# A change to a kernel

A Trainium2 kernel in raw Bass. Each change is traced through the code before it is run; then its result is given, and at the end why.

## The inputs

From the reference program:

~~~python
D_MODEL = 2048
BATCH = 1
SEQ = 256
DEPTH = 1
HEAD_DIM = 64
Q_BLOCK = 128
A_GROUPS = ((128, 1), (512, 4), (2048, 16))
A_HEADS_PER_GROUP = 4
A_HEADS = A_HEADS_PER_GROUP * len(A_GROUPS)
B_HEADS = 8
B_KV_HEADS = 2
B_WINDOW = 128
C_HEADS = 12
C_KV_HEADS = 2
CMP_BLOCK = 32
CMP_STRIDE = 16
CMP_HIDDEN = 256
SLC_BLOCK = 64
SLC_TOPK = 16
C_WINDOW = 512
N_BRANCHES = 3
D_FF = 5632
RMS_EPS = 1e-6
NEG_INF = -1e30
A_OUT = A_HEADS_PER_GROUP * HEAD_DIM
B_OUT = B_HEADS * HEAD_DIM
C_OUT = C_HEADS * HEAD_DIM
A_QKV_COLS = 3 * A_HEADS * HEAD_DIM
B_Q_COLS = B_HEADS * HEAD_DIM
B_KV_COLS = 2 * B_KV_HEADS * HEAD_DIM
C_Q_COLS = C_HEADS * HEAD_DIM
C_KV_COLS = 6 * C_KV_HEADS * HEAD_DIM
C_GATE_COLS = 3 * C_HEADS
GATE_COLS = N_BRANCHES * D_MODEL
IN_COLS = A_QKV_COLS + B_Q_COLS + B_KV_COLS + C_Q_COLS + C_KV_COLS + C_GATE_COLS + GATE_COLS
DEPTH_2 = 2
GRID_W = 64
D_MIX = D_MODEL
N_MIXERS = 4
D_GROUP = D_MIX // N_MIXERS
N_NA_HEADS = D_GROUP // HEAD_DIM
def setup_inputs(seed=0):
    out = dict(first_inputs(seed))
    for name, value in second_inputs(seed + 1).items():
        if name != "x":
            out[name + "_2"] = value
    return out
def setup_inputs(seed=0):
    import zlib
    import numpy as np
    out = dict(_drawn_inputs(seed))
    spreads = {}
    factors = {'qk_gain': 3.149,
     'sinks': 8.0,
     'cmp_pos': 8.0,
     'ffn2_norm': 2.83,
     'norm_g_2': 8.0,
     'b_ada_2': 7.006,
     'na_rel_bias_2': 8.0,
     'conv_b_2': 8.0,
     'conv_ln_g_2': 8.0,
     'conv_ln_b_2': 8.0,
     'final_g_2': 5.523}
    for name, (base, spread) in spreads.items():
        noise = np.random.default_rng([zlib.crc32(name.encode()), seed]).standard_normal(out[name].shape)
        drawn = base * np.exp(spread * noise) if base else spread * noise
        out[name] = __import__('jax').numpy.asarray(drawn.astype(out[name].dtype))
    for name, factor in factors.items():
        out[name] = (out[name] * factor).astype(out[name].dtype)
    return out
~~~

## The kernel

This version passes the check below. Parts that the changes do not touch are left out, as marked.

~~~python
from contextlib import ExitStack
from math import prod
import numpy as np
import concourse.bass as bass
from concourse import mybir
F32 = mybir.dt.float32
F32R = mybir.dt.float32r
ALU = mybir.AluOpType
ACT = mybir.ActivationFunctionType
AXX = mybir.AxisListType.X
P = 128
S = 256
TT = S // P
D = 2048
DC = D // P
FF = 5632
FC = FF // P
DH = 64
EPS = 1e-6
W2 = 2 * P
KC = 4
SLAB = KC * W2
RING = 4
SPLIT_FFN, SPLIT_MIX = 4, 3
WN, WK = 512, 2
# ... lines 26 to 32 stand in the diff
PROJ, GATES, BRANCH, OUTG = 18, 24, 24, D // WN
BR_SLABS = 4 + 8 + 16
MIX_SLABS = 4 * PROJ + 4 + 8 + 4 * GATES + BR_SLABS + 8 * OUTG
# ... lines 36 to 49 left out
    for first, groups, ups in ((G_F1, FFN_GROUPS, GU_GROUPS), (G_MIX, MIX_GROUPS, 0), (G_F2, FFN_GROUPS, GU_GROUPS),
                               (G_LAY[0], LAY_GROUPS, 0), (G_LAY[1], LAY_GROUPS, 0)):
# ... lines 52 to 55 left out
ADA_GROUPS, ADA_LOADS = 12, 96
ADA_AT = [18 + m * 230 // ADA_LOADS for m in range(ADA_LOADS)]
PCOLS = (15, *range(15), 16, 17)
# ... lines 59 to 63 left out
NORMED = {1: (0, 2, 0), 2: (2, 2, 0), 3: (4, 2, 0), 4: (6, 2, 1), 5: (8, 2, 1), 6: (10, 2, 1),
          10: (12, 2, 2), 11: (14, 2, 2), 12: (16, 1, 3), 13: (17, 2, 4), 14: (19, 2, 4), 15: (21, 2, 4),
          16: (23, 1, 5), 17: (24, 1, 5)}
# ... lines 67 to 73 stand in the diff
def slopes(n):
    return [float(v) for v in np.float32(2.0) ** (np.float32(-8.0) * np.arange(1, n + 1, dtype=np.float32) / np.float32(n))]
SL_A, SL_B, SL_C = slopes(12), slopes(8), slopes(12)
CONST, _at = {}, 0
for _name, _w in (("ident", P), ("ones", P), ("blocks", P), ("eps", 1),
                  ("dist", 5 * S), ("cdist", 2 * NCMP), ("cmask", 2 * NCMP),
                  ("cos", S), ("sin", S), ("rot", P), ("dpos", 2 * S), ("dneg", 2 * S),
                  ("dft", 2 * P), ("dcos", 2 * S), ("dsin", 2 * S), ("wmask", DH)):
    CONST[_name] = (_at, _at + _w)
    _at += _w
CONST_COLS = _at
# ... lines 85 to 88 left out
BASE_END, MIX_END = CONST["eps"][1], CONST["cmask"][1]
def constant_table():
# ... lines 91 to 101 left out
    def tiles(keep, dist=d):
        m = np.where(keep, dist, NEG)
        return m[P:, :]
    put("dist", np.concatenate([tiles((d >= 0) & (d <= 128)), tiles((d >= 0) & (d % 4 == 0)),
                                tiles((d >= 0) & (d % 16 == 0)), tiles((d >= 0) & (d <= 127)),
                                tiles(d >= 0)], axis=1))
# ... lines 108 to 110 left out
    half = DH // 2
# ... lines 112 to 116 left out
    for m in range(P):
        first = m % DH < half
# ... lines 119 to 129 left out
    col = p % DH
    start = np.clip(col - 8, 0, DH - 16)
    kc = np.arange(DH)
# ... lines 133 to 146 left out
PARAMS = _at
SCR = 2 * SLAB
AT = 2 * SLAB
# ... lines 150 to 156 stand in the diff
CTMP = CHID + 4 * 2 * NCMP
# ... lines 158 to 168 stand in the diff
CT = LG + 16 * S
UPAD = CT + 8 * S
UW = S + TAPS - 1
CY = UPAD + 4 * UW
NB = CY + 4 * S
LSQ = NB + 48 * DH
LT1, LT2 = LSQ + 1024, LSQ + 2048
LEB = LT2 + 1024
LPT = LEB + 2048
# ... lines 178 to 184 stand in the diff
MSP = GT + 16 * S
# ... lines 186 to 192 stand in the diff
    def mark(self, *key):
        key = key[0] if len(key) == 1 else key
        self.n += 1
        self.marks[key] = self.n
        return self.handle, 1
    def after(self, *key):
        key = key[0] if len(key) == 1 else key
        return self.handle, self.marks[key] if self.final else 1
def build(nc, a, out, const, marks, final):
    ctx = ExitStack()
    with ctx:
# ... lines 204 to 227 left out
        sinks = sb("sinks_b", [P, 8])
        logit = sb("logit_b", [P, 4, 8])
        negmax = sb("negmax", [P, 2, 6])
        den = sb("den", [P, 2, 6])
        rden = sb("rden", [P, 2, 6])
        gn = sb("gn", [P, TT, 36])
        kc = sb("kc", [P, NCMP])
        vc = sb("vc", [P, 2, DH])
# ... lines 236 to 246 left out
        osp = over("heads_split", [P, 12, 2, S], F32R, u_at + OSP)
        msp = over("merged_split", [P, 2, DC, S], F32R, u_at + MSP)
        ps = ctx.enter_context(nc.psum_tensor("ps", [P, 8, 512], F32))
        def u(start, *shape):
            v = U[0:shape[0], start:start + prod(shape[1:])]
            if len(shape) == 3:
                v = v.rearrange("p (a b) -> p a b", a=shape[1])
            if len(shape) == 4:
                v = v.rearrange("p (a b c) -> p a b c", a=shape[1], b=shape[2])
            return v
        def cst(name, rows=P):
            lo, hi = CONST[name]
            if hi <= BASE_END:
                return base[0:rows, lo:hi]
            at = DIST + lo - BASE_END if hi <= MIX_END else LATE_AT + lo - MIX_END
            return U[0:rows, at:at + hi - lo]
        def pcol(name, j=0, n=1):
            return par[:, PCOL[name] + j:PCOL[name] + j + n]
        ident, ones, blocks, eps = cst("ident"), cst("ones"), cst("blocks"), cst("eps")
        lnx = u(LNX, P, S)
        lgt, w2 = u(LGT, P, 3, 32), u(W2C, P, 2, 2, DH)
        y = u(SCR, P, TT, D)
# ... lines 269 to 277 stand in the diff
        nbias = u(NB, P, 8, 6, DH)
        def shifted(b):
            return u(LSQ + 1024 * (b % 2), P, 4, S)
# ... lines 281 to 294 left out
        h_ready, turned, squared, mean_done, root_done, rstd_ready, scaled, rounded = (signal(n) for n in (
# ... lines 296 to 298 left out
        pe_out = signal("small_products")
        pool_out = signal("masked_bias")
        act_out = signal("act_results")
        vec_out = signal("vector_results")
        part_done = signal("branch_part")
        scores, biased, expd, probs = (signal(n) for n in ("scores", "biased", "exponentials", "probs"))
        ptr, ptc, pv, o_out = (signal(n) for n in ("probs_transposed", "probs_copied", "values_summed", "heads_out"))
# ... lines 306 to 309 left out
        def stage_view(n, chunks, cols):
            return stage[:, n % RING, 0:chunks * cols].rearrange("p (c w) -> p c w", c=chunks)
        def quarters(w, col, split=True, k0=0, k1=DC // KC):
# ... lines 313 to 325 left out
        def wide_slabs(w, col, k0=0, k1=DC // WK):
# ... lines 327 to 336 left out
        def stream():
            ffn_slabs(a["ffn1_w_gu"][0], a["ffn1_w_down"][0])
            w_in = a["w_in"][0]
            for p in range(PROJ):
                col = PCOLS[p]
# ... lines 342 to 347 left out
                if CMP_P0 <= p < CMP_P0 + CMP_STEPS:
                    kv, half = divmod(p - CMP_P0, 2)
# ... lines 350 to 391 left out
        nth, nth_pool, nth_vec, slot, before, _user, _k = {}, {}, {}, {}, {}, {}, 0
# ... lines 393 to 421 left out
        def slab_part(n, which, width=SLAB):
            return (ws if in_wide_ring(n) else narrow_ws)[:, slot[n], which, 0:width]
        def size(n):
            return sum(prod(dst.shape[1:]) * dst.shape[0] for dst, _ in slabs[n]) // P
# ... lines 426 to 428 left out
            return ps[:, 2 * PAIR[g]:2 * PAIR[g] + 2, :]
        def gate_acc(f):
            return 1 - PAIR[(G_F1, G_F2)[f]]
# ... lines 432 to 499 stand in the diff
        rowbuf = u(4096, P, len(PARAM_TILES), P)
        def param_rows(t, r0, src):
            n, w = src.shape
            return rowbuf[r0:r0 + n, t, 0:w], src
        by_rows = lambda ap: ap.rearrange("(r c) -> r c", c=P)
        PAR_LOADS = [param_rows(1, 0, by_rows(a["mix_norm"][0])), param_rows(1, 16, by_rows(a["ffn2_norm"][0]))]
        PAR_LOADS += [param_rows(1, 32 + 16 * kv, a["cmp_pos"][0, kv].rearrange("(c e) d -> c (e d)", e=2)) for kv in range(2)]
# ... lines 507 to 523 left out
        def _(sp):
            def load(n):
                if n >= RING:
                    sp.wait_ge(*released(n - RING))
                for dst, src in slabs[n]:
                    sp.dma_start(dst, src).then_inc(slab_in[n % RING], 16)
            def load_ada(f, m):
                at = ADA_LOADS * f + m
# ... lines 532 to 550 left out
            for b in range(4):
                cols = slice(b * WN, (b + 1) * WN)
# ... lines 553 to 578 left out
            def store(T, k, done):
                cols = slice(k * (D // 2), (k + 1) * (D // 2))
# ... lines 581 to 620 left out
        def _(pe):
            mm = nc.tensor.matmul
            def transpose(dst, src):
                n = src.shape[0]
                return nc.tensor.transpose(dst, src, ident[0:n, 0:n])
# ... lines 626 to 742 left out
            def turn_act(f, j):
                at = GU_GROUPS * f + j
# ... lines 745 to 813 left out
            def proj_lag(p):
                if p in NORMED:
# ... lines 816 to 819 left out
                    mm(ps[:, 5, 0:n * S], blocks, u(SQ + (p % 2) * 512, P, n * S), start=True, stop=True).then_inc(*pe_out.mark("pstat", p))
                if p in VALUES:
                    n = VALUES[p][1]
                    pe.wait_ge(evacuated, G_MIX + p + 1)
                    prev = max([q for q in VALUES if q < p], default=None)
                    if prev is not None:
                        pe.wait_ge(*act_out.after("vn", prev))
# ... lines 827 to 830 left out
                    last.then_inc(*pe_out.mark("vt", p))
            hid = u(CHID, P, 4, 2, NCMP)
            def compression(p):
                if CMP_P0 <= p < CMP_P0 + CMP_STEPS:
                    kv, half = divmod(p - CMP_P0, 2)
                    if p == CMP_P0:
                        pe.wait_ge(*vec_out.after("cblk"))
                    for q in range(2):
                        n = proj_at(p) + 4 + q
# ... lines 840 to 852 stand in the diff
                    pe.wait_ge(mix_in, MIXC)
                    for g in range(2):
                        for hc in range(2):
                            mm(ps[g * DH:(g + 1) * DH, 6, 64:64 + NCMP], w2[:, 0, hc, :], hid[:, hc, g, :], start=hc == 0, stop=hc == 1)
                    for g in range(2):
                        for hc in range(2):
                            last = mm(ps[0:NCMP, 6, 128 + g * DH:128 + (g + 1) * DH], hid[:, 2 + hc, g, :], w2[:, 1, hc, :],
                                      start=hc == 0, stop=hc == 1)
                    last.then_inc(*pe_out.mark("kcvc"))
                if p == CMP_P0 + CMP_STEPS + 3:
                    pe.wait_ge(*act_out.after("kcsq"))
                    mm(ps[:, 4, 0:NCMP], blocks, kcs[:, 0, :], start=True, stop=True).then_inc(*pe_out.mark("kcstat"))
            first_product(G_MIX, S_MIX, 1)
            pe.wait_ge(*vec_out.after("rdiag"))
            mm(ps[:, 5, 0:S], ones, u(LN, P, S), start=True, stop=True).then_inc(*pe_out.mark("rstd_b"))
# ... lines 868 to 874 left out
            def scores_of(un):
                key, segs = un["key"], un["segs"]
# ... lines 877 to 900 stand in the diff
                for i, T in enumerate((1, 0)):
                    for j in range(2):
                        last = mm(ps[:, 4 + j, i * S:(i + 1) * S], lq[rows_of(j), c, T * P:(T + 1) * P], lq[rows_of(j), 4 + c, :],
                                  start=True, stop=True)
                last.then_inc(*scores.mark("na", l, c))
            def na_transposes(l, hh):
# ... lines 907 to 909 left out
                for T in range(TT):
                    for kb in range(TT):
                        at = (1 - T) * S + kb * P
                        last = transpose(ps[:, 1, (2 * T + kb) * P:(2 * T + kb + 1) * P], na_e[:, hh % 2, at:at + P])
                last.then_inc(*ptr.mark("na", l, hh))
            def na_values(l, c):
                pe.wait_ge(*ptc.after("na", l, 2 * c + 1))
                if c:
                    pe.wait_ge(*o_out.after("na", l, c - 1))
                for T in range(TT):
                    for kb in range(TT):
                        for j in range(2):
                            at = (2 * T + kb) * P
                            last = mm(ps[rows_of(j), 3, T * P:(T + 1) * P], lv[:, kb, c, rows_of(j)], na_pt[j][:, at:at + P],
                                      start=kb == 0, stop=kb == TT - 1)
                last.then_inc(*pv.mark("na", l, c))
            def ret_scores(l, c):
# ... lines 927 to 931 left out
                last.then_inc(*scores.mark("ret", l, c))
# ... lines 933 to 940 left out
            first = units_mix()
# ... lines 942 to 967 left out
            def heads(c):
# ... lines 969 to 1123 left out
        def _(act):
            fn = nc.scalar.activation
            def chained(ins, *key):
                ins.then_inc(*act_out.mark(*key))
                act.wait_ge(*act_out.after(*key))
# ... lines 1129 to 1171 left out
            def gain_h(r, b, gain, shift):
# ... lines 1173 to 1175 left out
                for c in range(4):
                    m = 4 * b + c
                    last = fn(shifted(b)[:, c, :], turn_bank(r, b, c // 2)[:, c % 2, :], ACT.Identity, scale=gain[:, m:m + 1],
                              bias=shift[:, m:m + 1])
# ... lines 1180 to 1238 left out
            for p in range(PROJ + 1):
                round_upto(proj_at(p + 1) + 2)
                if p < PROJ and p in NORMED:
# ... lines 1242 to 1244 left out
                    if back:
                        act.wait_ge(*pe_out.after("pstat", back[-1]))
                    fn(u(SQ + (p % 2) * 512, P, n, S), qk[:, c0:c0 + n, :], ACT.Square).then_inc(*act_out.mark("psq", p))
                q = p - 1
                round_upto(proj_at(p + 1) + 3)
                if q in NORMED:
                    n = NORMED[q][1]
                    act.wait_ge(*pe_out.after("pstat", q))
                    back = [r for r in NORMED if r < q and (r - q) % 2 == 0]
                    if q == 10:
                        act.wait_ge(*pe_out.after("kcstat"))
                        fn(kcs[:, 1, :], ps[:, 4, 0:NCMP], ACT.Ln, bias=eps, scale=1.0 / DH).then_inc(*act_out.mark("kcln"))
                    chained(fn(u(LN + (q % 2) * 512, P, n * S), ps[:, 5, 0:n * S], ACT.Ln, bias=eps, scale=1.0 / DH), "pln", q)
                    if back:
                        act.wait_ge(*vec_out.after("qk", back[-1]))
                    fn(u(RS + (q % 2) * 512, P, n * S), u(LN + (q % 2) * 512, P, n * S), ACT.Exp, scale=-0.5).then_inc(*act_out.mark("prs", q))
                    if q == 10:
                        fn(kcs[:, 2, :], kcs[:, 1, :], ACT.Exp, scale=-0.5).then_inc(*act_out.mark("kcrs"))
                if q in VALUES:
                    v0, n = VALUES[q]
                    act.wait_ge(*pe_out.after("vt", q))
                    act.wait_ge(*rstd_ready.after(1))
                    turned_v = ps[:, 7, 0:n * S].rearrange("p (c t d) -> p c t d", c=n, t=TT)
                    for T in range(TT):
                        last = fn(vn[:, T, v0:v0 + n, :], turned_v[:, :, T, :], ACT.Identity, scale=rstd[:, 1, T:T + 1])
# ... lines 1270 to 1279 stand in the diff
                    fn(kcs[:, 0, :], ps[:, 6, 64:64 + NCMP], ACT.Square).then_inc(*act_out.mark("kcsq"))
# ... lines 1281 to 1309 stand in the diff
                if step == 1:
                    act.wait_ge(*pe_out.after("gn"))
                    for T in range(TT):
                        last = fn(gn[:, T, :], ps[:, 7, 36 * T:36 * T + 36], ACT.Tanh, scale=half_rstd[:, T:T + 1])
                    last.then_inc(*act_out.mark("gn"))
                if step > 0:
                    p = step - 1
                    act.wait_ge(evacuated, gg + 1 + p + 1)
                    fn(merged[:, 2 * p:2 * p + 2, :], merged[:, 2 * p:2 * p + 2, :], ACT.Tanh, scale=0.5).then_inc(*act_out.mark("gate", p))
                if step < len(first):
                    round_upto(n + 3)
                    exps(first[step])
                    round_upto(n + 4)
                if step > 0:
# ... lines 1324 to 1330 stand in the diff
            n += 12
            for p in range(8):
                round_upto(n + 2 * p + 4)
                act.wait_ge(*vec_out.after("merged", 2, p))
                fn(msp[:, 0, 2 * p:2 * p + 2, :], merged[:, 2 * p:2 * p + 2, :], ACT.Identity, scale=0.5).then_inc(*rounded.mark("merged", p))
# ... lines 1336 to 1342 left out
            for l in range(2):
# ... lines 1344 to 1352 left out
                for p in range(PIECE + 1):
# ... lines 1354 to 1361 left out
                    if 10 <= p < 18:
                        hh, e = p - 10, p % 2
                        act.wait_ge(*biased.after("na", l, hh))
                        for i in range(TT):
                            cols = na_e[:, e, i * S:(i + 1) * S]
# ... lines 1367 to 1435 left out
            for k in range(2):
                cols = slice(k * (D // 2), (k + 1) * (D // 2))
# ... lines 1438 to 1442 left out
        def _(dve):
            v = nc.vector
            def chained(ins, *key):
                ins.then_inc(*vec_out.mark(*key))
                dve.wait_ge(*vec_out.after(*key))
# ... lines 1448 to 1453 left out
                chained(v.tensor_scalar(half, meansq[:, r % 2, :], -0.5 / D, -0.5 * EPS, ALU.mult, ALU.add), "half", r)
# ... lines 1455 to 1510 left out
            def ada(f, m):
# ... lines 1512 to 1518 left out
                else:
                    dve.wait_ge(ada_load, ADA_LOADS * f + m)
                    ins = v.scalar_tensor_tensor(total, w[:, 0, :], cact[:, 2 * k:2 * k + 1], total, ALU.mult, ALU.add)
# ... lines 1522 to 1626 left out
            for p in range(PROJ + 1):
                if p < PROJ:
                    bank = acc(G_MIX + p)
                    dve.wait_ge(slab_done, proj_at(p) + 4)
                    done = None
                    if p in VALUES:
                        n = VALUES[p][1]
                        prev = [q for q in VALUES if q < p and (q - p) % 2 == 0]
# ... lines 1635 to 1646 left out
                if q in NORMED:
# ... lines 1648 to 1650 left out
                    v.scalar_tensor_tensor(qk[:, c0:c0 + n, :], qk[:, c0:c0 + n, :], pcol("qk_gain", row), u(RS + (q % 2) * 512, P, n, S),
                                           ALU.mult, ALU.mult).then_inc(*vec_out.mark("qk", q))
                if q == 10:
                    dve.wait_ge(*act_out.after("kcrs"))
                    v.scalar_tensor_tensor(kc[:, :], ps[:, 6, 64:64 + NCMP], pcol("qk_gain", 5), kcs[:, 2, :], ALU.mult, ALU.mult
                                           ).then_inc(*vec_out.mark("kc"))
                if p == CMP_GROUP + 1:
                    dve.wait_ge(evacuated, G_MIX + CMP_GROUP + 1)
                    for kv in range(2):
                        dst = u(CBLK + kv * 480, P, DC, 30)
                        for g in range(2):
                            for e in range(2):
                                at = CRAW + kv * S + e
                                one = U[g * DH:(g + 1) * DH, at:at + 1]
                                src = bass.AP(one.tensor, one.offset, [one.ap[0], [2, DC], [CMP_STRIDE, NCMP]])
                                last = v.tensor_copy(dst[e * DH:(e + 1) * DH, :, g * NCMP:(g + 1) * NCMP], src)
                    chained(last, "craw")
                    for kv in range(2):
                        dst = u(CBLK + kv * 480, P, DC, 30)
                        pos = pcol("cmp_pos", 16 * kv, 16).unsqueeze(2).broadcast_to([P, DC, 30])
                        last = v.tensor_tensor(dst, dst, pos, ALU.add)
                    last.then_inc(*vec_out.mark("cblk"))
# ... lines 1673 to 1725 stand in the diff
                    p = step - 1
                    dve.wait_ge(slab_done, sA + 4 * step)
                    v.tensor_tensor(merged[:, 2 * p:2 * p + 2, :], acc(gg + 1 + p).rearrange("p (c s) -> p c s", c=2), by_token(2), ALU.mult
                                    ).then_inc(evacuated, 1)
                if step < len(first):
                    slab_lo(sA + 4 * step + 2)
                    bias_of(first[step])
# ... lines 1733 to 1736 left out
                if step == 2:
                    dve.wait_ge(*act_out.after("gn"))
                    chained(v.tensor_scalar(gn[:, :, :], gn[:, :, :], 0.5, 0.5, ALU.mult, ALU.add), "gn")
# ... lines 1740 to 1742 left out
            def merge(br, pair, g):
                G = merged[:, 16 * br + 2 * pair:16 * br + 2 * pair + 2, :]
                product_ = acc(g).rearrange("p (c s) -> p c s", c=2)
                dve.wait_ge(*act_out.after("gate", 8 * br + pair))
                v.scalar_tensor_tensor(G, G, 1.0, product_, ALU.add, ALU.mult).then_inc(evacuated, 1)
                if br > 0:
                    dve.wait_ge(evacuated, g + 1)
                    M = merged[:, 2 * pair:2 * pair + 2, :]
                    v.tensor_tensor(M, M, G, ALU.add).then_inc(*vec_out.mark("merged", br, pair))
            def merged_rest(p):
                dve.wait_ge(*rounded.after("merged", p))
                v.scalar_tensor_tensor(msp[:, 1, 2 * p:2 * p + 2, :], merged[:, 2 * p:2 * p + 2, :], 0.5,
                                       msp[:, 0, 2 * p:2 * p + 2, :].bitcast(F32), ALU.mult, ALU.subtract).then_inc(*merged_ready.mark(p))
            for pair in range(8):
                dve.wait_ge(*((slab_done, n + pair // 2 + 1) if pair % 2 else part_done.after(g)))
                merge(0, pair, g)
# ... lines 1759 to 1765 stand in the diff
                merge(1, pair, g)
                g += 1
                if pair == 1:
                    heads_rest(5)
# ... lines 1770 to 1778 left out
            for p in range(OUTG + 1):
# ... lines 1780 to 1782 left out
                if p > 0:
                    X, sums = x[:, :, (p - 1) * WN:p * WN], acc2(g + p - 1)
                    if p == OUTG:
                        dve.wait_ge(*token_half.after(2))
                        v.tensor_tensor(X[:, 0], X[:, 0], sums[:, 0], ALU.add).then_inc(*x_half.mark(2))
                        dve.wait_ge(slab_done, n + 8 * p)
                        v.tensor_tensor(X[:, 1], X[:, 1], sums[:, 1], ALU.add).then_inc(evacuated, 1)
                    else:
                        dve.wait_ge(slab_done, n + 8 * p)
                        v.tensor_tensor(X, X, sums, ALU.add).then_inc(evacuated, 1)
# ... lines 1793 to 1804 left out
            for l in range(2):
# ... lines 1806 to 1810 left out
                def taps(first_tap, last_tap):
                    for at in range(first_tap, min(last_tap, 4 * TAPS)):
                        k, c = at // 4, at % 4
                        col = pcol("conv_w_2a" if l == 0 else "conv_w_2b", at)
# ... lines 1815 to 1817 left out
                        else:
                            dve.wait_ge(*vec_out.after("tap", l, c, k - 1))
                            ins = v.scalar_tensor_tensor(cy[:, c, :], src, col, cy[:, c, :], ALU.mult, ALU.add)
                        ins.then_inc(*vec_out.mark("tap", l, c, k))
                def some_taps(p, part):
                    if p >= TAP0:
                        if p == TAP0 and part == 0:
                            dve.wait_ge(evacuated, g0 + 4)
                        at = (p - TAP0) * TAPN + part * TAPN // 4
                        taps(at, at + TAPN // 4)
                def evacuate(q):
                    bank, k2 = acc(g0 + q), acc(g0 + q).rearrange("p (c s) -> p c s", c=2)
# ... lines 1830 to 1835 left out
                    elif q in (2, 3):
# ... lines 1837 to 1839 left out
                        ins = v.scalar_tensor_tensor(mid, u(LT2, P, 2, S), 1.0, mid, ALU.add, ALU.mult)
# ... lines 1841 to 1852 left out
                    else:
                        dve.wait_ge(*act_out.after("lexp", l, q))
                        ins = v.scalar_tensor_tensor(lgate[:, 2 * (q - 18):2 * (q - 18) + 2, :], u(LT2, P, 2, S), 1.0, k2, ALU.add, ALU.mult)
# ... lines 1856 to 2061 left out
~~~

## The check

Each version is built for the chip and then run in the instruction-level simulator with its race detector on. The run must end, and the outputs must be finite and agree with the reference within bounds. A version can fail by a data race, a semaphore race, a deadlock, NaN or inf, wrong values, a read of memory that it has not written, or a refusal by the build. The simulator fills memory that was never written with NaN and refuses most reads of bytes that still belong to an earlier tile.

## Change 1, to the kernel above

~~~diff
--- before.py
+++ after.py
@@ -26,7 +26,7 @@
 DOWN = FC // WK
 NCMP, CMP_STRIDE, CMP_END = 15, 16, 31
 TAPS = 31
-SHIFT = 32
+SHIFT = 16
 GU_GROUPS, DOWN_GROUPS = FF // WN, D // WN
 GU_SLABS = 16 * GU_GROUPS
 FFN_SLABS, FFN_GROUPS = GU_SLABS + DOWN * DOWN_GROUPS, GU_GROUPS + DOWN_GROUPS
@@ -67,7 +67,7 @@
 VALUES = {7: (0, 2), 8: (2, 2), 9: (4, 2), 12: (6, 1), 16: (7, 1), 17: (8, 1)}
 CMP_GROUP = 0
 LAST_OF = ((0, 6, 9), (4, 12, 12), (12, 17, 17))
-HEADS_AT = {6: 0, 12: 1, 14: 2, 22: 3}
+HEADS_AT = {6: 0, 10: 1, 14: 2, 18: 3, 22: 4}
 A_COLS, B_Q, C_Q, C_KV = 2304, 2304, 3072, 3840
 CGATE0, GATE0 = 4608, 4644
 NEG = 1e33
@@ -150,7 +150,7 @@
 SILU = AT + 2 * FC * S
 ADA_RING = SILU + 2 * WN
 ADA_ACC = ADA_RING + 2 * SLAB
-QK, VN, OSP = 0, 25 * S, 16
+QK, VN, OSP = 0, 25 * S, 48
 GT = VN + TT * 9 * P
 SQ, LN, RS, VRAW = GT, GT + 1024, GT + 2048, GT + 3072
 CRAW, CBLK, CHID = GT + 4096, GT + 4608, GT + 5568
@@ -158,11 +158,10 @@
 CRAWH = CTMP + S
 W2C = GT + 8192
 OT = GT + 48 * S
-T1 = 384
-EW = T1 + 3 * S
-EB = OT + 12 * S
-PT = EB + 2 * EW
-DIST = PT + 9 * P
+EB = OT + 4 * S
+EW, PW = (6 * P, 12 * P), (6 * P, 12 * P)
+PT = EB + sum(EW)
+DIST = PT + sum(PW)
 LQ, LV = 0, 16 * S
 FX = LV + 2 * TT * 4 * P
 LG = FX + 4 * S
@@ -178,7 +177,7 @@
 TAP0, TAPN = 5, 8
 GATED = NB
 LATE_AT = SILU
-UN = DIST + MIX_END - BASE_END
+UN = max(DIST + MIX_END - BASE_END, ADA_ACC + 2 * WN)
 LNX = LPT
 YRS = LPT + 512
 LGT = 8192
@@ -186,7 +185,7 @@
 GATE_B, FINAL_B, DIAG, RES = 0, 8192, CT, CY
 assert YRS + S <= LATE_AT and FINAL_B + D <= CT and DIAG + 2 * WN <= UPAD
 assert RES + TT * D <= LSQ
-assert LATE_AT + CONST_COLS - MIX_END <= UN and ADA_ACC + 2 * WN <= UN
+assert LATE_AT + CONST_COLS - MIX_END <= UN
 class Signal:
     def __init__(self, handle, marks, final):
         self.handle, self.marks, self.final, self.n = handle, marks, final, 0
@@ -269,9 +268,9 @@
         yrs = u(YRS, P, S)
         merged = u(GT, P, 48, S)
         qk, vn = u(QK, P, 25, S), u(VN, P, TT, 9, P)
-        oT = u(OT, P, 12, S)
-        ebufs = {"mix": u(EB, P, 2, EW)}
-        pts = {"mix": u(PT, P, 9 * P)}
+        oT = u(OT, P, 4, S)
+        probs_at = [u(EB, P, EW[0]), u(EB + EW[0], P, EW[1])]
+        turned_at = [u(PT, P, PW[0]), u(PT + PW[0], P, PW[1])]
         lq, lv = u(LQ, P, 16, S), u(LV, P, 2 * TT, 4, P)
         lgate, cT, cy = u(LG, P, 16, S), u(CT, P, 8, S), u(CY, P, 4, S)
         upad, fx = u(UPAD, P, 4, UW), u(FX, P, 4, S)
@@ -432,68 +431,73 @@
         def turn_bank(r, b, half):
             return ps[:, (6 if r in (1, 2) or b % 2 == 0 else 4) + half, :].rearrange("p (c s) -> p c s", c=2)
         def pt_bank(i):
-            return ps[:, 1 if i < 4 else 7, (i % 4) * P:(i % 4 + 1) * P] if i < 8 else ps[:, 3, S:S + P]
+            return ps[:, (1, 7, 5)[i // 4], (i % 4) * P:(i % 4 + 1) * P]
         dist = cst("dist").rearrange("p (t c) -> p t c", t=5)
         def dist_of(table, T):
             return dist[:, table, P:S] if T == 0 else dist[:, table, :]
-        def segment(T, bank, col, ecol, n, q, k, half, **more):
-            return dict(T=T, bank=bank, col=col, ecol=ecol, n=n, q=q, k=k, half=half, **more)
-        def block_of(T, col, n, val):
-            return dict(T=T, col=col, n=n, v=val)
-        def finish(units, name):
+        def segment(bank, col, ecol, n, q, k, half, T, dist, slope):
+            return dict(bank=bank, col=col, ecol=ecol, n=n, half=half, dist=dist, slope=slope,
+                        q=q[half * DH:(half + 1) * DH, T * P:(T + 1) * P], k=k[half * DH:(half + 1) * DH, 0:n])
+        def block_of(half, col, n, val):
+            return dict(half=half, col=col, n=n, v=val)
+        def units_mix():
+            units = []
+            def unit(T, width, segs, blocks, out, **more):
+                for half in range(2):
+                    mine = [b for b in blocks if b["half"] == half]
+                    for b in mine:
+                        b["first"], b["last"] = b is mine[0], b is mine[-1]
+                units.append(dict(T=T, width=width, segs=segs, blocks=blocks, out=out, E=probs_at[T], pT=turned_at[T], **more))
+            for c in range(2):
+                for T in (1, 0):
+                    n = (T + 1) * P
+                    place = {(0, 0): (4, 0), (0, 1): (4, n), (0, 2): (5, 0) if T else (4, 2 * n),
+                             (1, 0): (6, 0), (1, 1): (6, n), (1, 2): (5, S) if T else (6, 2 * n)}
+                    order = ((0, 2), (1, 0), (0, 0), (1, 1), (0, 1), (1, 2))
+                    segs = [segment(*place[half, g], (3 * half + g) * n, n, qk[:, 2 * g + c, :], qk[:, 6 + 2 * g + c, :], half, T,
+                                    dist_of(g, T), SL_A[4 * g + 2 * c + half]) for half, g in order]
+                    blks = [block_of(half, (3 * half + g) * n + kb * P, P, vn[:, kb, 2 * g + c, half * DH:(half + 1) * DH])
+                            for g in range(3) for kb in range(T + 1) for half in range(2)]
+                    unit(T, 3 * n, segs, blks, c, kind="a", softmax=[(0, 3 * n), (3 * n, 3 * n)])
+            for j in range(4):
+                for T in (1, 0):
+                    n = (T + 1) * P
+                    w = n + 1
+                    segs = [segment(4 + 2 * g, 0, g * w, n, qk[:, 12 + j, :], qk[:, 16, :], g, T, dist_of(3, T), SL_B[j + 4 * g])
+                            for g in range(2)]
+                    blks = [block_of(g, g * w + kb * P, P, vn[:, kb, 6, g * DH:(g + 1) * DH]) for kb in range(T + 1) for g in range(2)]
+                    unit(T, w, segs, blks, 2 + j, kind="b", sink=j, softmax=[(0, w), (w, w)])
+            for j in range(6):
+                for T in (1, 0):
+                    n = (T + 1) * P
+                    w = 2 * n + NCMP
+                    q, cd = qk[:, 17 + j, :], cst("cdist")[:, T * NCMP:(T + 1) * NCMP]
+                    big = {(g, i): segment(4 + 2 * g, i * n, g * w + i * n, n, q, qk[:, 23 + i, :], g, T, dist_of(4, T), SL_C[j + 6 * g])
+                           for g in range(2) for i in range(2)}
+                    small = [segment(5 if T else 4 + 2 * g, g * P if T else 2 * n, g * w + 2 * n, NCMP, q, kc[:, :], g, T, cd, SL_C[j + 6 * g])
+                             for g in range(2)]
+                    segs = [small[0], big[1, 0], big[0, 0], big[1, 1], big[0, 1], small[1]]
+                    blks = [block_of(g, g * w + i * n + kb * P, P, vn[:, kb, 7 + i, g * DH:(g + 1) * DH])
+                            for i in range(2) for kb in range(T + 1) for g in range(2)]
+                    blks += [block_of(g, g * w + 2 * n, NCMP, vc[0:NCMP, g, :]) for g in range(2)]
+                    unit(T, w, segs, blks, 6 + j, kind="c", gate=j,
+                         softmax=[(g * w + at, m) for g in range(2) for at, m in ((2 * n, NCMP), (0, n), (n, n))])
             for i, un in enumerate(units):
-                un["key"] = (*name, i)
+                un["key"] = ("mix", i)
                 un["prev"] = units[i - 1]["key"] if i else None
                 un["prev2"] = units[i - 2]["key"] if i > 1 else None
-                un["e"], un["E"], un["pT"] = i % 2, ebufs[name[0]], pts.get(name[0])
-                for T in range(TT):
-                    mine = [b for b in un["blocks"] if b["T"] == T]
-                    for b in mine:
-                        b["first"], b["last"] = b is mine[0], b is mine[-1]
             return units
-        def units_mix():
-            units = []
-            for hh in range(4):
-                half, c = hh % 2, [(4 * g + hh) // 2 for g in range(3)]
-                vcols = slice(half * DH, half * DH + DH)
-                segs = [segment(0, 4, g * P, g * P, P, qk[:, c[g], :], qk[:, 6 + c[g], :], half, dist=dist_of(g, 0), slope=SL_A[4 * g + hh])
-                        for g in range(3)]
-                segs += [segment(1, 5 + g // 2, (g % 2) * S, T1 + g * S, S, qk[:, c[g], :], qk[:, 6 + c[g], :], half, dist=dist_of(g, 1),
-                                 slope=SL_A[4 * g + hh]) for g in range(3)]
-                blks = [block_of(0, g * P, P, vn[:, 0, c[g], vcols]) for g in range(3)]
-                blks += [block_of(1, T1 + g * S + kb * P, P, vn[:, kb, c[g], vcols]) for g in range(3) for kb in range(TT)]
-                units.append(dict(segs=segs, blocks=blks, half=half, out=oT[:, hh // 2, :],
-                                  softmax=[dict(col=0, n=384), dict(col=T1, n=768)]))
-            for hh in range(8):
-                j, g = hh % 4, hh // 4
-                vcols = slice(g * DH, g * DH + DH)
-                segs = [segment(T, 4 + T, 0, T1 * T, (T + 1) * P, qk[:, 12 + j, :], qk[:, 16, :], g, dist=dist_of(3, T), slope=SL_B[hh])
-                        for T in range(TT)]
-                blks = [block_of(T, T1 * T + kb * P, P, vn[:, kb, 6, vcols]) for T in range(TT) for kb in range(T + 1)]
-                units.append(dict(segs=segs, blocks=blks, half=g, out=oT[:, 2 + j, :], sink=hh,
-                                  softmax=[dict(col=0, n=P + 1), dict(col=T1, n=S + 1)]))
-            for hh in range(12):
-                j, g = hh % 6, hh // 6
-                vcols = slice(g * DH, g * DH + DH)
-                q = qk[:, 17 + j, :]
-                segs, soft, blks, cmps = [], [], [], []
-                for T in range(TT):
-                    n, e0 = (T + 1) * P, T1 * T
-                    cb, cc = (4, S) if T == 0 else (6, 0)
-                    ce = e0 + 2 * n
-                    for i in range(2):
-                        segs.append(segment(T, 4 + T, i * n, e0 + i * n, n, q, qk[:, 23 + i, :], g, dist=dist_of(4, T), slope=SL_C[hh]))
-                    segs.append(segment(T, cb, cc, ce, NCMP, q, kc[:, :], g, dist=cst("cdist")[:, T * NCMP:(T + 1) * NCMP], slope=SL_C[hh]))
-                    soft += [dict(col=ce, n=NCMP, mask=cst("cmask")[:, T * NCMP:(T + 1) * NCMP]), dict(col=e0, n=n), dict(col=e0 + n, n=n)]
-                    blks += [block_of(T, e0 + i * n + kb * P, P, vn[:, kb, 7 + i, vcols]) for i in range(2) for kb in range(T + 1)]
-                    cmps.append(block_of(T, ce, NCMP, vc[0:NCMP, g, :]))
-                units.append(dict(segs=segs, blocks=blks + cmps, half=g, out=oT[:, 6 + j, :], gate=hh, softmax=soft))
-            return finish(units, ("mix",))
+        def o_at(un):
+            return ps[:, 3, un["T"] * P:(un["T"] + 1) * P]
+        def heads_at(k):
+            return oT[:, 2 * (k % 2):2 * (k % 2) + 2, :]
         def rows_of(j):
             return slice(j * DH, j * DH + DH)
         def na_bias(hh):
             one = u(NB + hh * 6 * DH, P, 1)
             return bass.AP(one.tensor, one.offset, [one.ap[0], [2 * DH, TT], [1, S]])
+        def hidden_rows(j):
+            return slice(j * DH, j * DH + 2 * NCMP)
         na_e = u(LEB, P, 2, 1024)[:, :, 0:512]
         na_pt = [u(LPT, P, 512), u(LT2 + 512, P, 512)]
         ret_e, ret_decay = na_e, u(LEB, P, 2, 1024)[:, :, 512:1024]
@@ -840,13 +844,15 @@
                         pe.wait_ge(*slab_loaded(n))
                         for kk in range(KC):
                             c = KC * (2 * half + q) + kk
-                            last = mm(ps[0:2 * NCMP, 4, kv * W2:(kv + 1) * W2], u(CBLK + kv * 480, P, DC, 30)[:, c, :],
-                                      stage_view(n, KC, W2)[:, kk, :], start=c == 0, stop=c == DC - 1)
+                            last = mm(ps[hidden_rows(c % 2), 4, kv * W2:(kv + 1) * W2], u(CBLK + kv * 480, P, DC, 30)[:, c, :],
+                                      stage_view(n, KC, W2)[:, kk, :], start=c < 2, stop=c >= DC - 2)
                         last.then_inc(slab_done, 1)
                 if p == CMP_P0 + CMP_STEPS + 1:
                     pe.wait_ge(*act_out.after("chid"))
                     for k in range(4):
-                        last = transpose(ps[:, 4, 30 * k:30 * k + 30], u(CRAWH, 30, 4, P)[:, k, :])
+                        for j in range(2):
+                            r = hidden_rows(j)
+                            last = mm(ps[:, 4, 30 * k:30 * k + 30], u(CRAWH, P, 4, P)[r, k, :], ident[r, r], start=j == 0, stop=j == 1)
                     last.then_inc(*pe_out.mark("hidt"))
                 if p == CMP_P0 + CMP_STEPS + 2:
                     pe.wait_ge(*act_out.after("hid"))
@@ -877,24 +883,21 @@
                 if un["prev"] is not None:
                     pe.wait_ge(*biased.after(un["prev"]))
                 for seg in segs:
-                    rows_ = slice(seg["half"] * DH, seg["half"] * DH + DH)
-                    last = mm(ps[:, seg["bank"], seg["col"]:seg["col"] + seg["n"]],
-                              seg["q"][rows_, seg["T"] * P:(seg["T"] + 1) * P], seg["k"][rows_, 0:seg["n"]],
-                              start=True, stop=True)
+                    last = mm(ps[:, seg["bank"], seg["col"]:seg["col"] + seg["n"]], seg["q"], seg["k"], start=True, stop=True)
                 last.then_inc(*scores.mark(key))
             def transposes_of(un):
                 pe.wait_ge(*probs.after(un["key"]))
                 if un["prev"] is not None:
                     pe.wait_ge(*ptc.after(un["prev"]))
-                    pe.wait_ge(*o_out.after(un["prev"]))
                 for i, b in enumerate(un["blocks"]):
-                    last = transpose(pt_bank(i)[0:b["n"], :], un["E"][:, un["e"], b["col"]:b["col"] + b["n"]])
+                    last = transpose(pt_bank(i)[0:b["n"], :], un["E"][:, b["col"]:b["col"] + b["n"]])
                 last.then_inc(*ptr.mark(un["key"]))
             def values_of(un):
                 pe.wait_ge(*ptc.after(un["key"]))
-                for i, b in sorted(enumerate(un["blocks"]), key=lambda ib: ib[1]["T"]):
-                    last = mm(ps[un["half"] * DH:(un["half"] + 1) * DH, 3, b["T"] * P:(b["T"] + 1) * P],
-                              b["v"], un["pT"][0:b["n"], i * P:(i + 1) * P], start=b["first"], stop=b["last"])
+                if un["prev2"] is not None:
+                    pe.wait_ge(*o_out.after(un["prev2"]))
+                for i, b in enumerate(un["blocks"]):
+                    last = mm(o_at(un)[rows_of(b["half"])], b["v"], un["pT"][0:b["n"], i * P:(i + 1) * P], start=b["first"], stop=b["last"])
                 last.then_inc(*pv.mark(un["key"]))
             def na_scores(l, c):
                 pe.wait_ge(*(biased.after("na", l, 2 * c - 1) if c else vec_out.after("pad", l)))
@@ -1270,10 +1273,12 @@
                     last.then_inc(*act_out.mark("vn", q))
                 if p == CMP_P0 + CMP_STEPS:
                     act.wait_ge(slab_done, proj_at(p))
-                    fn(u(CRAWH, 30, 512), ps[0:2 * NCMP, 4, :], ACT.Silu).then_inc(*act_out.mark("chid"))
+                    for j in range(2):
+                        last = fn(u(CRAWH, P, 512)[hidden_rows(j)], ps[hidden_rows(j), 4, :], ACT.Copy)
+                    last.then_inc(*act_out.mark("chid"))
                 if p == CMP_P0 + CMP_STEPS + 1:
                     act.wait_ge(*pe_out.after("hidt"))
-                    fn(u(CHID, P, 120), ps[:, 4, 0:120], ACT.Copy).then_inc(*act_out.mark("hid"))
+                    fn(u(CHID, P, 120), ps[:, 4, 0:120], ACT.Silu).then_inc(*act_out.mark("hid"))
                 if p == CMP_P0 + CMP_STEPS + 2:
                     act.wait_ge(*pe_out.after("kcvc"))
                     fn(vc[0:NCMP, :, :], ps[0:NCMP, 6, 128:256].rearrange("p (g d) -> p g d", g=2), ACT.Copy).then_inc(*act_out.mark("vc"))
@@ -1281,29 +1286,27 @@
             gg, sA = G_MIX + PROJ, S_GATES
             def exps(un):
                 act.wait_ge(*biased.after(un["key"]))
-                for i, sm in enumerate(un["softmax"]):
-                    last = fn(un["E"][:, un["e"], sm["col"]:sm["col"] + sm["n"]], un["E"][:, un["e"], sm["col"]:sm["col"] + sm["n"]],
-                              ACT.Exp, bias=negmax[:, un["e"], i:i + 1], accum_out=den[:, un["e"], i:i + 1])
+                T = un["T"]
+                for i, (col, n) in enumerate(un["softmax"]):
+                    last = fn(un["E"][:, col:col + n], un["E"][:, col:col + n], ACT.Exp, bias=negmax[:, T, i:i + 1],
+                              accum_out=den[:, T, i:i + 1])
                 last.then_inc(*expd.mark(un["key"]))
             def pt_copies(un):
                 act.wait_ge(*ptr.after(un["key"]))
-                if un["prev"] is not None:
-                    act.wait_ge(*pv.after(un["prev"]))
-                full, pT = sum(b["n"] == P for b in un["blocks"]), un["pT"]
-                last = fn(pT[:, 0:4 * P], ps[:, 1, :], ACT.Copy)
-                if full > 4:
-                    w = min(full, 8) - 4
-                    last = fn(pT[:, 4 * P:(4 + w) * P], ps[:, 7, 0:w * P], ACT.Copy)
-                if full > 8:
-                    last = fn(pT[:, 8 * P:9 * P], ps[:, 3, S:S + P], ACT.Copy)
-                if full < len(un["blocks"]):
-                    k = len(un["blocks"]) - full
-                    last = fn(pT[0:NCMP, full * P:(full + k) * P], ps[0:NCMP, 7, (full - 4) * P:(full - 4 + k) * P], ACT.Copy)
+                if un["prev2"] is not None:
+                    act.wait_ge(*pv.after(un["prev2"]))
+                count, full, pT = len(un["blocks"]), sum(b["n"] == P for b in un["blocks"]), un["pT"]
+                for at in range(0, full, 4):
+                    k = min(full - at, 4)
+                    last = fn(pT[:, at * P:(at + k) * P], ps[:, (1, 7, 5)[at // 4], 0:k * P], ACT.Copy)
+                if full < count:
+                    bank = (1, 7, 5)[full // 4]
+                    last = fn(pT[0:NCMP, full * P:count * P], ps[0:NCMP, bank, 0:(count - full) * P], ACT.Copy)
                 last.then_inc(*ptc.mark(un["key"]))
             first = units_mix()
             def heads_hi(k, last_unit):
                 act.wait_ge(*o_out.after(first[last_unit]["key"]))
-                fn(osp[:, 2 * k:2 * k + 2, 0, :], oT[:, 2 * k:2 * k + 2, :], ACT.Copy).then_inc(*rounded.mark("heads", k))
+                fn(osp[:, 2 * k:2 * k + 2, 0, :], heads_at(k), ACT.Copy).then_inc(*rounded.mark("heads", k))
             for step in range(len(first) + 1):
                 n = sA + 4 * step
                 round_upto(n + 2)
@@ -1324,7 +1327,6 @@
                     pt_copies(first[step - 1])
                 if step in HEADS_AT:
                     heads_hi(HEADS_AT[step], step - 3)
-            heads_hi(4, -3)
             n = sA + 4 * GATES
             round_upto(n + 6)
             heads_hi(5, -1)
@@ -1673,53 +1675,55 @@
             sg, gg, sA = S_CG, G_MIX + PROJ, S_GATES
             dve.wait_ge(slab_done, sA)
             v.tensor_copy(u(CTMP, 36, S), acc(gg)[0:36, 0:S]).then_inc(evacuated, 1)
+            def of_heads(un, col, *shape):
+                E, n = un["E"], prod(shape)
+                both = E[:, 0:2 * un["width"]].rearrange("p (g w) -> p g w", g=2)[:, :, col:col + n]
+                return both.rearrange("p g (i w) -> p g i w", i=shape[0]) if len(shape) == 2 else both
             def bias_of(un):
                 dve.wait_ge(*scores.after(un["key"]))
-                e = un["e"]
+                E, T, kind = un["E"], un["T"], un["kind"]
                 if un["prev2"] is not None:
                     dve.wait_ge(*ptr.after(un["prev2"]))
-                if "sink" in un:
-                    for at in (P, T1 + S):
-                        v.tensor_copy(un["E"][:, e, at:at + 1], sinks[:, un["sink"]:un["sink"] + 1])
+                if kind == "b":
+                    sink = sinks[:, :].rearrange("p (g j) -> p g j", g=2)[:, :, un["sink"]:un["sink"] + 1]
+                    v.tensor_copy(of_heads(un, un["width"] - 1, 1), sink)
                 for seg in un["segs"]:
-                    sc = ps[:, seg["bank"], seg["col"]:seg["col"] + seg["n"]]
-                    dst = un["E"][:, e, seg["ecol"]:seg["ecol"] + seg["n"]]
-                    if seg.get("nbias") is not None:
-                        last = v.tensor_tensor(dst, sc, seg["nbias"], ALU.add)
-                    else:
-                        last = v.scalar_tensor_tensor(dst, seg["dist"], -seg["slope"], sc, ALU.mult, ALU.add)
+                    last = v.scalar_tensor_tensor(E[:, seg["ecol"]:seg["ecol"] + seg["n"]], seg["dist"], -seg["slope"],
+                                                  ps[:, seg["bank"], seg["col"]:seg["col"] + seg["n"]], ALU.mult, ALU.add)
                 chained(last, "bias", un["key"])
-                for i, sm in enumerate(un["softmax"]):
-                    last = v.reduce_max(negmax[:, e, i:i + 1], un["E"][:, e, sm["col"]:sm["col"] + sm["n"]], AXX, negate=True)
+                if kind == "c":
+                    n = (T + 1) * P
+                    tops = negmax[:, T, 0:6].rearrange("p (g b) -> p g b", g=2)
+                    v.reduce_max(tops[:, :, 0:1], of_heads(un, 2 * n, NCMP), AXX, negate=True)
+                    last = v.reduce_max(tops[:, :, 1:3], of_heads(un, 0, 2, n), AXX, negate=True)
+                else:
+                    last = v.reduce_max(negmax[:, T, 0:2], of_heads(un, 0, un["width"]), AXX, negate=True)
                 last.then_inc(*biased.mark(un["key"]))
             def normalise(un):
-                e, k = un["e"], len(un["softmax"])
+                E, T, k = un["E"], un["T"], len(un["softmax"])
                 dve.wait_ge(*expd.after(un["key"]))
-                for i, sm in enumerate(un["softmax"]):
-                    if sm.get("mask") is not None:
-                        cols = un["E"][:, e, sm["col"]:sm["col"] + sm["n"]]
-                        chained(v.tensor_tensor(cols, cols, sm["mask"], ALU.mult), "msk", un["key"], i)
-                        chained(v.reduce_sum(den[:, e, i:i + 1], cols, AXX), "msum", un["key"], i)
-                if un.get("gate") is not None:
-                    chained(v.tensor_scalar(den[:, e, 0:k], den[:, e, 0:k], 1e-30, None, ALU.max), "dmax", un["key"])
-                chained(v.reciprocal(rden[:, e, 0:k], den[:, e, 0:k]), "rden", un["key"])
-                if un.get("gate") is not None:
-                    gcols = gn[:, :, 3 * un["gate"]:3 * un["gate"] + 3]
-                    rv = rden[:, e, 0:6].rearrange("p (t b) -> p t b", t=TT)
+                if un["kind"] == "c":
+                    cols = of_heads(un, 2 * (T + 1) * P, NCMP)
+                    mask = cst("cmask")[:, T * NCMP:(T + 1) * NCMP].unsqueeze(1).broadcast_to([P, 2, NCMP])
+                    chained(v.tensor_tensor(cols, cols, mask, ALU.mult), "msk", un["key"])
+                    chained(v.reduce_sum(den[:, T, 0:6].rearrange("p (g b) -> p g b", g=2)[:, :, 0:1], cols, AXX), "msum", un["key"])
+                    chained(v.tensor_scalar(den[:, T, 0:k], den[:, T, 0:k], 1e-30, None, ALU.max), "dmax", un["key"])
+                chained(v.reciprocal(rden[:, T, 0:k], den[:, T, 0:k]), "rden", un["key"])
+                if un["kind"] == "c":
+                    gcols = gn[:, T, :].rearrange("p (g c) -> p g c", g=2)[:, :, 3 * un["gate"]:3 * un["gate"] + 3]
+                    rv = rden[:, T, 0:6].rearrange("p (g b) -> p g b", g=2)
                     chained(v.tensor_tensor(rv, rv, gcols, ALU.mult), "rgate", un["key"])
-                for i, sm in enumerate(un["softmax"]):
-                    cols = un["E"][:, e, sm["col"]:sm["col"] + sm["n"]]
-                    last = v.tensor_scalar(cols, cols, rden[:, e, i:i + 1], None, ALU.mult)
+                for i, (col, n) in enumerate(un["softmax"]):
+                    last = v.tensor_scalar(E[:, col:col + n], E[:, col:col + n], rden[:, T, i:i + 1], None, ALU.mult)
                 last.then_inc(*probs.mark(un["key"]))
             def head_out(un):
                 dve.wait_ge(*pv.after(un["key"]))
-                r0 = un["half"] * DH
-                v.tensor_copy(un["out"][r0:r0 + DH, :], ps[r0:r0 + DH, 3, 0:S]).then_inc(*o_out.mark(un["key"]))
+                v.tensor_copy(oT[:, un["out"] % 4, un["T"] * P:(un["T"] + 1) * P], o_at(un)).then_inc(*o_out.mark(un["key"]))
             first = units_mix()
             dve.wait_ge(mix_in, MIXC)
             def heads_rest(k):
                 dve.wait_ge(*rounded.after("heads", k))
-                v.tensor_tensor(osp[:, 2 * k:2 * k + 2, 1, :], oT[:, 2 * k:2 * k + 2, :], osp[:, 2 * k:2 * k + 2, 0, :].bitcast(F32),
+                v.tensor_tensor(osp[:, 2 * k:2 * k + 2, 1, :], heads_at(k), osp[:, 2 * k:2 * k + 2, 0, :].bitcast(F32),
                                 ALU.subtract).then_inc(*heads_ready.mark(k))
             for step in range(len(first) + 1):
                 if step > 0:
@@ -1759,7 +1763,6 @@
                 g += 1
                 if pair == 5:
                     head_out(first[-1])
-            heads_rest(4)
             n += 4
             for pair in range(8):
                 dve.wait_ge(slab_done, n + pair + 1)
~~~

### Trace

1. The hunks, in order.
 - `SHIFT` goes 32 to 16, `HEADS_AT` gains a fifth entry, `OSP` goes 16 to 48.
 - `EB`, `EW`, `PW`, `PT`, `DIST` and `UN` are laid out anew. `oT` shrinks to 4 chunks; E and pT get one buffer per T.
 - `pt_bank` becomes banks 1, 7, 5. Units become (head pair, T). `o_at` and `heads_at` are new.
 - The compression product is split over rows 0:30 and 64:94 of bank 4. Silu moves after the summing transpose.
 - PE waits change: `o_out(prev)` leaves `transposes_of`, and `o_out(prev2)` enters `values_of`. In `pt_copies`, `pv(prev)` becomes `pv(prev2)`.
 - DVE softmax uses grouped views. `heads_hi(4, -3)` and the late `heads_rest(4)` go.

2. Space. GT = 6400+2304 = 8704 and OT = 8704+12288 = 20992. EB = 22016, PT = 24320, DIST = 26624. The tables take 1280+60 = 1340, ending at 27964. ADA_ACC = 27648, and with 1024 it ends at 28672, so UN = 28672 (before: 28860). The late tables take 3008 from 24576 and end at 27584, so the assert holds. DIST now also covers the ADA ring (25600 to 27648). It overlapped ADA_ACC before, so its load already had to follow the ADA work; the load line is left out.

3. Sizes. For kind a, T=1: six segments of 256 give 1536 = EW[1], and 12 blocks give 1536 = PW[1]. T=0 gives 768 and 6 blocks. For kind c, T=1: w = 527, 2w = 1054, 10 blocks. T=0: w = 271, 6 blocks. Everything fits.

4. Is every score column inside its bank? Kind a, T=1: bank 4 at 0 and 256, bank 6 at 0 and 256, bank 5 at 0 (half 0) and 256 (half 1). T=0: banks 4 and 6 at 0, 128, 256. Kind c, T=1: big ones fill banks 4 and 6, small ones sit in bank 5 at 0 and 128. T=0: small at 256 of banks 4 and 6. None crosses 512.

5. Bank 5 now holds both T=1 scores and blocks 8 to 11. Unit 0's transposes write it after `probs`, so its own bias has read it. Unit 1 (T=0) does not touch bank 5. Unit 2's scores write it; do they follow `ptc(0)`? `scores_of` waits `biased(1)` only. ACT issues `pt_copies(0)` in step 1, before `round_upto(n + 2)` of step 2. A PE product of step 2 past its first slabs needs that rounding, and ScalarE is strict FIFO. The PE call order is left out, so whether the scores follow step 2's own slabs is not shown. Order is plausible, not proven.

6. Bank 3. `values_of(i)` writes one 128-column half and waits `o_out(prev2)`. `head_out(i-1)` reads the other half on DVE. The Trainium skill's PSUM page says different columns of one bank and quadrant still collide. Is there another order? The last `head_out` stands in the branch loop, so the main loop evidently handles unit step-2 in step. Then `head_out(i-1)` is in DVE step i+1; the PE step of `values_of(i)` is left out. Products of step i+2 need DVE's `slab_lo` of step i+2, which comes later in the DVE stream. The four deciding lines are left out; no printed line makes the pair concurrent.

7. Start flags in bank 3. `first` is per half, and half 0 and half 1 write different quadrants. A start for T=0 clears bits of the finished T=1 group only; its data stays.

8. pT and E reuse. Unit i-2 has the same T. `pt_copies` waits `pv(prev2)`, `bias_of` waits `ptr(prev2)`, and `transposes_of` waits `ptc(prev)` for banks 1 and 7. The buffers' chains are complete.

9. `pt_copies` for kind c, T=1: full 8, count 10. Banks 1 and 7 are copied whole, then bank 5, 0:256, rows 0:15. T=0: full 4, count 6, bank 7 columns 0:256. For a, T=1 three full copies. Only written rows are read.

10. `oT` ring. Outs 0,1 (units 0-3), 2,3 (4-7), 4,5 in slots 0,1 (8-11), 6,7 (12-15), 8,9 (16-19), 10,11 (20-23). HEADS_AT steps 6, 10, 14, 18, 22 wait units 3, 7, 11, 15, 19, and the tail waits unit 23. Unit 8 overwrites slot 0 at about step 10, four steps after head group 0. The DVE remainder presumably runs in the lines before step 2's `gn`, so reuse stays behind it.

11. `osp` over `qk`. Group k covers 48+1024k on. Group 3 spans 3120 to 4144: chunks 12 to 16, kind b only, finished. Group 4 spans 4144 to 5168: chunks 16 to 20, whose last user is j=3, units 18 and 19. It waits unit 19's output. Later units read chunks 21 to 24. Group 5 comes after unit 23 and ends at 6192, below vn. `SHIFT`'s use is left out; its change by -16 beside OSP's +32 cannot be judged.

12. Softmax. For c the order per g is compressed, then 0, then n. `tops[:, :, 0:1]` and `tops[:, :, 1:3]` match it. Gate columns are 18g+3j = 3(6g+j), correct. Sinks index 4g+j, correct. Kind a's heads 2c+half use chunk 2g+c and slope 4g+2c+half, matching before. The mask broadcasts over g. Reduce outputs hold 2 or 4 values per partition, as the inputs give.

13. Compression. Even c goes to rows 0:30, odd c to 64:94; start at c<2, stop at c>=14. The quadrants differ, so neither start clears the other. ACT copies exactly those rows to CRAWH. The products with `ident[r, r]` sum both halves, then Silu acts on the sum, which is the right place. CRAWH ends at GT+6456, below W2C at GT+8192.

14. Those summing products have K=30 at rows 0 and at 64, back to back into bank 4. The skill says two row tiles writing one bank and quadrant can collide on the chip. Kind a's and c's bank 5 pair has the same trait, spaced apart by `order` and by kind c's `segs` list. PE issues and completes matmuls in program order, so in the simulator's instruction-level order the sum is right. Whether its detector reports row tiles is not shown; this stays a risk.

15. Weighing. Indices, sizes, slots and values all close. The riskiest new accesses are the row-tile pair in bank 4 and PE writing bank 3 beside DVE's `head_out`. The latter is closed most plausibly by the slab split order around `slab_lo(sA + 4 * step + 2)`, the former by in-order matmuls. No certain fault was found. The forecast is a pass; a bank conflict is the runner-up.

Verdict before the run: it passes the check (chance of passing: 66 in 100).

### Result

The version failed with a data race.

~~~text
PsumBankConflict: PSUM bank conflict (core 0): PE WRITE(ps) and the earlier PE WRITE(ps) both use PSUM bank 4, partitions 0-31, and nothing orders them: the earlier instruction is PE instruction #4282 and engine PE is only synchronized with PE instructions through #4205. PSUM collision: two Tensor Engine matmuls from different row tiles (stationary operands at SBUF partitions 0 and 64, tiling mode 32x128) write the same PSUM bank quadrant (partitions 0-127 and 0-127) without ordering. The PE array runs different row tiles of one tiling mode concurrently; on trn2 this is NRT error 1004 (PSUM_COLLISION) at 4 or more fp32 columns per matmul and silently wrong sums at 1-2 columns.
Prior Instruction I-8896 :  PE Matmult wait:S[act_results]>=22 out=[dt.float32@ps_set+2048:[[4096, 128], [1, 30]]] in=[dt.float32@base_consts_set:[[385, 30], [1, 30]], dt.float32@U_51_set+14648:[[28672, 30], [1, 128]]] start_tensor_calc=True stop_tensor_calc=False tile_size=(32, 128) tile_position=(0, 0) 
Current Instruction I-8897 :  PE Matmult out=[dt.float32@ps_set+2048:[[4096, 128], [1, 30]]] in=[dt.float32@base_consts_set+24704:[[385, 30], [1, 30]], dt.float32@U_51_set+1849656:[[28672, 30], [1, 128]]] start_tensor_calc=False stop_tensor_calc=True tile_size=(32, 128) tile_position=(64, 0) 
~~~

## Trying a fix

Step 14 names this fault: PE instruction #4282 (I-8896, rows 0) and I-8897 (rows 64) share bank 4 unordered. A completion wait must part every change of row tile there, and also the first and last score segments sharing bank 5.

~~~diff
--- before.py
+++ after.py
@@ -853,4 +853,7 @@
                         for j in range(2):
                             r = hidden_rows(j)
+                            if k or j:
+                                last.then_inc(*pe_out.mark("hidpart", k, j))
+                                pe.wait_ge(*pe_out.after("hidpart", k, j))
                             last = mm(ps[:, 4, 30 * k:30 * k + 30], u(CRAWH, P, 4, P)[r, k, :], ident[r, r], start=j == 0, stop=j == 1)
                     last.then_inc(*pe_out.mark("hidt"))
@@ -884,5 +887,10 @@
                     pe.wait_ge(*biased.after(un["prev"]))
                 for seg in segs:
+                    shared = any(s["bank"] == seg["bank"] and s["half"] != seg["half"] for s in segs)
+                    if shared and seg is segs[-1]:
+                        pe.wait_ge(*pe_out.after("rowtile", key))
                     last = mm(ps[:, seg["bank"], seg["col"]:seg["col"] + seg["n"]], seg["q"], seg["k"], start=True, stop=True)
+                    if shared and seg is segs[0]:
+                        last.then_inc(*pe_out.mark("rowtile", key))
                 last.then_inc(*scores.mark(key))
             def transposes_of(un):
~~~

Seven waits separate the eight summing products, and one wait per T=1 unit of kinds a and c separates its bank 5 pair. Each wait follows its own increment on PE, so none can deadlock, and the added marks shift later counts consistently. No space is added. The remaining risk is a later fault hidden so far, above all bank 3 between values_of and head_out, or bank 5 reuse. A pass is more likely than not. Chance of passing: 68 in 100.

The patched version failed with a data race.

~~~text
PsumBankConflict: PSUM bank conflict (core 0): PE WRITE(ps) and the earlier DVE READ(ps) both use PSUM bank 3, partitions 0-31, and nothing orders them: the earlier instruction is DVE instruction #551 and engine PE is only synchronized with DVE instructions through #550. Two engines may not access one 2048-byte PSUM bank within the same 32-partition quadrant at the same time, reads included and whether or not their bytes overlap (here partitions 0-127 on DVE and 0-63 on PE): the bank is one single-ported RAM per partition and the hardware does not arbitrate. On trn2 the NEFF runs to completion and NRT reports TRAINIUM_NC_ERROR_TYPE_PSUM_COLLISION (NRT_EXEC_COMPLETED_WITH_ERR, code 1004), a colliding read can return corrupted data and a colliding Activation or DVE write is mostly dropped; measured for every pairing of a PE write, an Activation read or write and a DVE read or write in one block, clean across quadrants and across banks. Order the two with a semaphore wait, or put them on different banks. (neuron-cc's scheduler fences such pairs, in a pass concourse does not run; Tile se
~~~

### A second try, on top of the first

The bank 4 fault of the first try is gone; another that it hid now shows. The message, cut at "Tile se", sets a PE write of partitions 0-63 of bank 3 against DVE read #551 of partitions 0-127, with PE synchronized through #550. That fits values_of(i) against head_out(i-1), whose copy reads all 128 partitions of o_at. Likely #550 belongs to `bias_of(i+1)`, reached through `biased`, `exps` and ptc, with head_out(i-1) next. The change replaced the o_out(prev) wait by o_out(prev2): disjoint columns, same bank and quadrants. The repair here keeps both on bank 3 and the same quadrants and orders the previous read before the values; values_of is the latest place for that. Bank 5 has the same unproved reuse between pt_copies(i) and the scores of unit i+2, so scores_of must wait ptc(prev2).

~~~diff
--- before.py
+++ after.py
@@ -886,4 +886,6 @@
                 if un["prev"] is not None:
                     pe.wait_ge(*biased.after(un["prev"]))
+                if un["prev2"] is not None:
+                    pe.wait_ge(*ptc.after(un["prev2"]))
                 for seg in segs:
                     shared = any(s["bank"] == seg["bank"] and s["half"] != seg["half"] for s in segs)
@@ -903,6 +905,6 @@
             def values_of(un):
                 pe.wait_ge(*ptc.after(un["key"]))
-                if un["prev2"] is not None:
-                    pe.wait_ge(*o_out.after(un["prev2"]))
+                if un["prev"] is not None:
+                    pe.wait_ge(*o_out.after(un["prev"]))
                 for i, b in enumerate(un["blocks"]):
                     last = mm(o_at(un)[rows_of(b["half"])], b["v"], un["pT"][0:b["n"], i * P:(i + 1) * P], start=b["first"], stop=b["last"])
~~~

PE now starts unit i's values only after head_out(i-1) has read bank 3, and unit i+2's scores only after pt_copies(i) has read bank 5. The kernel before the change waited o_out(prev) even earlier, in transposes_of, so that wait should not deadlock; the ptc wait rests on transposes likely running one step after their scores. Hidden faults in oT or osp reuse remain possible. A pass is likelier than not. Chance of passing: 76 in 100.

The patched version passed the check.

The run passed; the patched version was not run on a chip. The waits cure both reported collisions. They give up any overlap of the two row tiles in the summing products, and of a unit's values with the previous `head_out`. "so scores_of must wait ptc(prev2)" is not shown: step 5 found that order plausible, and the call order is left out, so this wait may add nothing. No run reported the pair of score segments in bank 5, but while they share that bank they need a wait or an explicit drain between them: they are matmuls from different row tiles of one tiling mode that write the same quadrants. No run tested the `ptc` wait or the `"rowtile"` wait alone.

## Why change 1 failed

The Trainium skill's PSUM page gives both rules: software must keep different row tiles off one bank and quadrant at once, and two engines may not use one bank and quadrant together, even in different columns. A chip is harmed as well: at 30 columns the first gives error 1004.

Before the change, one transpose per `k` read only rows 0 to 29, in the row tile at 0, each attention unit read one half, and `transposes_of` waited for `o_out` of the previous unit.

The trace in hindsight. Step 14 found the place and named the rule, but kept it only as a risk, on the ground that "PE issues and completes matmuls in program order, so in the simulator's instruction-level order the sum is right". In-order start and completion does not prevent overlap: the Trainium skill's TensorE page shows row tiles starting about 4 ns apart and running concurrently. `ident[r, r]` with `hidden_rows(j)` at 0 and 64, and no wait inside the `j` loop, showed it before the run.

Step 15 repeated this as "the former by in-order matmuls", and took bank 3 as "closed most plausibly by the slab split order", which the first try's run refutes. Step 2 is inexact, without effect on the result: the old `DIST` began at 27520, already inside the ADA ring, and the new one covers the ring only from 26624.

Step 6 left bank 3 at "no printed line makes the pair concurrent", which is no ordering. `o_out.after(un["prev2"])` does not cover `head_out` of the previous unit. The first try's run raced on that bank. The patched version waits for `un["prev"]` instead, so it orders that pair directly.

To carry over. When matmuls from different row tiles of one tiling mode write the same PSUM bank and quadrant, put a completion wait or an explicit drain between them or give them different banks; in-order issue and completion on TensorE does not replace it. When a wait is moved to an older unit, check that the newer unit's read of the same bank is still ordered, even in other columns.
